# A change to a kernel

A Trainium2 kernel in Tile. Each change is traced through the code before it is run; then its result is given, and at the end why.

## The inputs

From the reference program:

~~~python
D_MODEL = 1024
BATCH = 1
SEQ = 256
DEPTH = 2
GRID_W = 64
CTX_LEN = 256
EPS = 1e-6
NA_HEAD_DIM = 64
NA_HEADS = D_MODEL // (2 * NA_HEAD_DIM)
NA_WIN_ROWS = 8
NA_WIN_COLS = 16
NA_W = NA_HEADS * NA_HEAD_DIM
GDN_HEAD_DIM = 128
GDN_HEADS = D_MODEL // (2 * GDN_HEAD_DIM)
GDN_W = GDN_HEADS * GDN_HEAD_DIM
GDN_CONV = 5
GDN_CHUNK = 64
EVEN_IN = 3 * NA_W + 4 * GDN_W + 4 * GDN_HEADS
EVEN_MIX = NA_W + GDN_W
MLA_V = 128
MLA_HEADS = D_MODEL // MLA_V
MLA_NOPE = 128
MLA_ROPE = 64
MLA_Q_RANK = 384
MLA_KV_RANK = 256
MLA_IN = MLA_Q_RANK + MLA_KV_RANK + MLA_ROPE
MLA_QBLOCK = 128
ROPE_THETA = 10000.0
PEER_KEYS = 128
PEER_EXPERTS = PEER_KEYS * PEER_KEYS
PEER_HEADS = 8
PEER_TOPK = 16
PEER_DKEY = 256
PEER_BLOCK = 128
N_EVEN = (DEPTH + 1) // 2
N_ODD = DEPTH // 2
CHUNK = 64
D_FF = 2816
CONV_W = D_MODEL
CONV_K = 3
CONV_GROUPS = 16
POOL_W = D_MODEL
POOL_WINDOWS = (2, 4, 8, 16)
POOL_GROUPS = len(POOL_WINDOWS)
POOL_GC = POOL_W // POOL_GROUPS
N_BRANCH = 2
def setup_inputs(seed=0):
    out = dict(first_inputs(seed))
    for name, value in second_inputs(seed + 1).items():
        if name != "x":
            out[name + "_2"] = value
    return out
def setup_inputs(seed=0):
    import zlib
    import numpy as np
    out = dict(_drawn_inputs(seed))
    spreads = {}
    factors = {'norm1_g': 4.111,
     'gdn_norm_g': 5.408,
     'na_rpb': 8.0,
     'mla_q_g': 8.0,
     'mla_kv_g': 8.0,
     'b_gate_2': 8.0,
     'b_pool_group_2': 6.739}
    for name, (base, spread) in spreads.items():
        noise = np.random.default_rng([zlib.crc32(name.encode()), seed]).standard_normal(out[name].shape)
        drawn = base * np.exp(spread * noise) if base else spread * noise
        out[name] = jnp.asarray(drawn.astype(out[name].dtype))
    for name, factor in factors.items():
        out[name] = (out[name] * factor).astype(out[name].dtype)
    return out
~~~

## The kernel

This version passes the check below. Parts that the changes do not touch are left out, as marked.

~~~python
import math
from contextlib import ExitStack, contextmanager
import numpy as np
import concourse.bass as bass
import concourse.tile as tile
from concourse import mybir
from concourse._compat import with_exitstack
F32 = mybir.dt.float32
F32R = mybir.dt.float32r
F16 = mybir.dt.float16
BF16 = mybir.dt.bfloat16
I32 = mybir.dt.int32
# ... lines 13 to 16 left out
P = 128
# ... lines 18 to 195 left out
def tile_blocks(ctx: ExitStack, tc: tile.TileContext, A, out, stop=None, dbg=None):
# ... lines 197 to 199 left out
    pps = ctx.enter_context(tc.tile_pool(name="ps", bufs=4, space=bass.MemoryType.PSUM))
    pdr = ctx.enter_context(tc.tile_pool(name="dr", bufs=1, space=bass.MemoryType.DRAM))
    scopes = [(base, {"H": 2, "T2": 4, "S": 24}, {"raw": (None, 0), "hl": (None, 0, 0)})]
    @contextmanager
    def phase(name, raw=0, hl=0, hw=1024, side="left", **tags):
        halt = False
        def pool(n):
            return tc.tile_pool(name=n, bufs=1, reuse_waits="tile", side=side)
        with pool(name + "w") as w, pool(name) as p:
            e = (p, tags, {"raw": (w, raw), "hl": (w, hl, hw)})
            scopes.append(e)
            try:
                yield
            except _Stop:
                halt = True
            scopes.remove(e)
        if halt:
            raise _Stop
    def stream(kind, skip=0):
        return [s[2][kind] for s in reversed(scopes) if s[2][kind][1]][skip]
    def T(tag, shape, dt=F32):
        uid[0] += 1
        for p, tags, _ in reversed(scopes):
            if tag in tags:
                return p.tile(shape, dt, tag=tag, name=f"t{uid[0]}", bufs=tags[tag])
        raise KeyError(tag)
    def const(shape, dt=F32, at=-1):
        uid[0] += 1
        return scopes[at][0].tile(shape, dt, tag=f"c{uid[0]}", name=f"c{uid[0]}", bufs=1)
    def PS(tag="b"):
        uid[0] += 1
        return pps.tile([P, 512], F32, tag=tag, name=f"p{uid[0]}")
# ... lines 232 to 237 left out
    def mm(o, l, r, first=True, last=True):
        nc.tensor.matmul(o, l, r, start=first, stop=last)
# ... lines 240 to 243 left out
    def tt(o, a, b, op, e=None):
        (e or nc.vector).tensor_tensor(o, a, b, op)
# ... lines 246 to 250 left out
    def stt(o, a, s, b, op0, op1):
        nc.vector.scalar_tensor_tensor(o, a, s, b, op0=op0, op1=op1)
    def f(ap):
        return ap.bitcast(F32)
    def load(src, n=2048, skip=0):
        uid[0] += 1
        w, raw = stream("raw", skip)
        t = w.tile([P, 2048], F32, tag="raw", name=f"w{uid[0]}", bufs=raw)
        nc.sync.dma_start(t[:, :n], src)
        return t
    def hl_part(raw, s, m, e=None):
        w, hl, hw = stream("hl")
        uid[0] += 1
        hi = w.tile([P, hw], F32R, tag="whi", name=f"wh{uid[0]}", bufs=hl)
        lo = w.tile([P, hw], F32R, tag="wlo", name=f"wl{uid[0]}", bufs=hl)
        i = nc.scalar.copy(hi[:, :m], raw[:, s : s + m])
        if pin[0]:
            tc.keep_in_program_order(i)
        tt(lo[:, :m], raw[:, s : s + m], f(hi[:, :m]), ALU.subtract, e)
        return hi, lo
    pin = [False]
    def feed(srcs, look):
        def parts():
            for src, n, e in srcs:
                raw = src() if callable(src) else load(src, n)
                hw = stream("hl")[2]
                for s in range(0, n, hw):
                    yield hl_part(raw, s, min(hw, n - s), e)
        it = parts()
        q = []
        def get():
            while len(q) <= look:
                p = next(it, None)
                if p is None:
                    break
                q.append(p)
            hi, lo = q.pop(0)
            return lambda s, w: (hi[:, s : s + w], lo[:, s : s + w])
        return get
    class Slab:
        def __init__(self, src, n=2048, gran=1024, e=None):
            raw = load(src, n)
            self.gran = gran
            self.parts = [hl_part(raw, s, min(gran, n - s), e) for s in range(0, n, gran)]
        def __call__(self, s, w):
            k, r = divmod(s, self.gran)
# ... lines 297 to 308 left out
    def split(dst, src):
        nc.scalar.copy(dst[0], src)
        tt(dst[1], src, f(dst[0]), ALU.subtract)
    def newton(v, n, scale, out_scale=1.0, v2=None):
# ... lines 313 to 315 left out
        else:
            stt(m, v, EPS, v2, ALU.add, ALU.add)
# ... lines 318 to 322 left out
        stt(t, t, -0.5 * c, y, ALU.mult, ALU.mult)
        stt(y, t, 1.5 * c, y, ALU.add, ALU.mult)
        tt(t, m, y, ALU.mult)
        tt(t, t, y, ALU.mult)
        stt(t, t, -10.0 / 3.0 * c**2, t, ALU.add, ALU.mult)
        stt(y, t, 5.0 * c**4, y, ALU.add, ALU.mult)
        return y
    def rstd_of(srcs, dim, scr):
        n = len(srcs)
        ss = T("S", [P, n])
        for k, s in enumerate(srcs):
            nc.scalar.activation(scr(k), s, AF.Square, accum_out=ss[:, k : k + 1])
        return newton(ss, n, 1.0 / dim)
    cst = const([P, C_N])
# ... lines 337 to 340 left out
    condT = const([P, 8, 2])
    nc.sync.dma_start(condT, A["cond"])
    n1 = const([P, 2, 8])
    n2 = const([P, 2, 8])
    nc.sync.dma_start(n1, A["n1"])
    nc.sync.dma_start(n2, A["n2"])
    sel2 = const([5, 2])
    nc.gpsimd.memset(sel2, 1.0)
    tt(sel2[:4, :], ident[:4, 0:2], ident[:4, 2:4], ALU.add)
    cact = const([P, 8, 2])
# ... lines 351 to 389 stand in the diff
            W = load(A["ada_w"][l, 2 * n + kh], 2048, kh)
# ... lines 391 to 413 stand in the diff
        return t
    def norm_T(srcs, dst, dim, xtag, groups=None, gain=None, at=0):
        n = len(srcs)
        xa = T(xtag, [P, n, dim])
        rs = rstd_of(srcs, dim, lambda k: xa[:, k, :])
        for k, s in enumerate(srcs):
            ts(xa[:, k, :], s, rs[:, k : k + 1], ALU.mult)
        w = n * P
        for j in range(dim // P):
            ps = PS("ab"[j % 2])
            for k in range(n):
                tp(ps[:, k * P : (k + 1) * P], xa[:, k, j * P : (j + 1) * P])
            h, o = dst[:, j, at * P : at * P + w]
            if gain is not None:
                g = gain[:, j : j + 1]
                nc.scalar.activation(h, ps[:, :w], AF.Copy, scale=g)
                stt(o, ps[:, :w], g, f(h), ALU.mult, ALU.subtract)
            else:
                tmp = T("T2", [P, 512])
                for c0, c1, s, b in groups(j):
                    nc.scalar.activation(tmp[:, c0:c1], ps[:, c0:c1], AF.Identity, bias=b, scale=s)
                nc.vector.tensor_copy(h, tmp[:, :w])
                tt(o, tmp[:, :w], f(h), ALU.subtract)
    def mod_tile(R, t, l, which, c, dst, xtag):
        ss = T("S", [P, 2])
        xa = T(xtag, [P, 1024])
        for n in range(2):
            ns = slice(n * 512, (n + 1) * 512)
            nc.scalar.activation(xa[:, ns], R[:, t, ns], AF.Square, scale=1.0 / 32, accum_out=ss[:, n : n + 1])
        rs = newton(ss[:, 0:1], 1, 1.0, 1.0, ss[:, 1:2])
        for n in range(2):
            ns = slice(n * 512, (n + 1) * 512)
            ts(xa[:, ns], R[:, t, ns], rs, ALU.mult)
# ... lines 447 to 449 left out
            tmp = T("T2", [P, 512])
            for j in range(4):
                sc = adaS[l][:, 2 * which + 1, 4 * n + j, c : c + 1]
                sh = adaS[l][:, 2 * which, 4 * n + j, c : c + 1]
# ... lines 454 to 456 left out
            tt(o, h4(tmp), f(h), ALU.subtract)
    def mod_groups(l, which, conds=(0, 1)):
        def g(j):
            sc, sh = adaS[l][:, 2 * which + 1, j, :], adaS[l][:, 2 * which, j, :]
            return [(256 * k, 256 * k + 256, sc[:, c : c + 1], sh[:, c : c + 1]) for k, c in enumerate(conds)]
        return g
    def proj_tok(wsrc, lhs, tiles, sink, nb=2, after=None, head=()):
        srcs = [lambda r=r: r for r in head] + [wsrc[i] for i in range(len(head), 2 * nb)]
        get = feed([(s, 2048, None) for s in srcs], 0)
        for n in range(nb):
            ws = [get() for _ in range(4)]
# ... lines 468 to 474 left out
    def stat_tile(ps, W, off, rhs, nk=8):
        for k in range(nk):
            mm3(ps, W(off + k * P, P), rhs[k] if isinstance(rhs, list) else rhs[:, k, :], k == 0, k == nk - 1)
    def softmax_rows(s, nk, mx, scale, tag="T2"):
# ... lines 479 to 482 left out
        nc.scalar.activation(p[:, :nk], s, AF.Exp, bias=nm, scale=scale, accum_out=sm)
        ri = T("S", [P, 1])
        nc.vector.reciprocal(ri, sm)
        ts(p[:, :nk], p[:, :nk], ri, ALU.mult)
        return p
    def h4(ap):
        return ap.rearrange("p (h d) -> p h d", d=P)
    def bc4(ap):
# ... lines 491 to 497 stand in the diff
        nc.sync.dma_start(cw, A["conv"])
        ones = const([P, P], F32, 1)
        nc.gpsimd.memset(ones, 1.0)
        rq = const([P, 16], F32, 1)
        gt = const([P, 4, 2, 2, 4], F32, 1)
        S3 = [P, 4, 2, 4]
        xg, e, z, z2, pl, g, be, t0, ngc, egc, kdc, bnd = (const(S3, F32, 1) for _ in range(12))
        al = const([P, 8], F32, 1)
        identb = const([P, P], BF16, 1)
        nc.gpsimd.tensor_copy(identb, ident)
        mneg = [const([P, 4, P], BF16, 1) for _ in range(2)]
        for d in range(2):
            tri = cst[:, None, C_TRI + d * P : C_TRI + (d + 1) * P].to_broadcast([P, 4, P])
# ... lines 511 to 513 left out
        def gates_head():
            for d in range(2):
                a = gdv[:, None, 8 + 4 * d : 12 + 4 * d].to_broadcast([P, 4, 4])
# ... lines 517 to 521 left out
        def gates():
# ... lines 523 to 540 left out
            stt(F(pl), F(pl), 2.0, F(z), ALU.mult, ALU.mult)
            ts(al, al, -1.0, ALU.mult)
            yield
            stt(F(g), F(xg), 0.0, F(pl), ALU.max, ALU.add)
            yield
            for d in range(2):
                tt(g[:, :, d, :], g[:, :, d, :], al[:, None, 4 * d : 4 * d + 4].to_broadcast([P, 4, 4]), ALU.mult)
            yield
        kt = T("T8", [P, 4, 512])
        qs = T("T8", [P, 4, 512])
# ... lines 551 to 553 left out
        with W1():
# ... lines 555 to 558 left out
            get = feed(srcs, 2)
            ps = PS()
            stat_tile(ps, get(), 0, hT)
            gr = T("T2", [16, 512])
            nc.scalar.copy(gr, ps[:16, :])
# ... lines 564 to 576 left out
            def conv_post(j, o):
                if j < 8:
                    sq = T("T2", [P, 512])
                    nc.scalar.activation(sq, o, AF.Square)
                    for t in range(4):
                        mm(ss[:, j * 4 + t : j * 4 + t + 1], sq[:, HS(t)], ones[:, 0:1])
                else:
# ... lines 584 to 586 left out
                    nc.scalar.copy(vk[:, :, HS(j - 8)], h4(pt))
            for j in range(12):
                W = get()
# ... lines 590 to 592 left out
                xp = T("G2", [P, 2, 260])
                nc.gpsimd.memset(xp[:, :, 0:2], 0.0)
                nc.gpsimd.memset(xp[:, :, 258:260], 0.0)
                nc.scalar.copy(xp[:, :, 2:258], ps.rearrange("p (s t) -> p s t", s=2))
                if j == 8:
                    kn = T("T8", [P, 4, 512])
                    vk = T("T8", [P, 4, 512])
# ... lines 600 to 608 left out
                ac = T("G2", [P, 2, 256])
                ts(ac, xp[:, :, 0:256], cw[:, j, 0:1], ALU.mult)
                for k in range(1, 5):
                    stt(ac, xp[:, :, k : k + 256], cw[:, j, k : k + 1], ac, ALU.mult, ALU.add)
                o = (qs, kt)[j // 4][:, j % 4, :] if j < 8 else T("G2", [P, 512])
                nc.scalar.activation(o, ac.rearrange("p s t -> p (s t)"), AF.Silu)
                post.append(lambda j=j, o=o: conv_post(j, o))
                if j > 0:
                    for _ in range(3):
                        next(gstep, None)
            knT = T("T8", [P, 4, 512])
            for j in range(8):
                W = get()
                ps = PS("ab"[j % 2])
# ... lines 623 to 668 left out
        def na_thread():
# ... lines 670 to 677 left out
            for hp in range(4):
# ... lines 679 to 684 left out
                for part in (1, 0):
                    nk = 2 if part == 0 else 4
# ... lines 687 to 732 left out
        def prep(t):
            U = T("H" if t < 2 else "U" if t == 2 else "T16", [P, 2, 4, 512])
# ... lines 735 to 752 left out
        def inv_thread(t):
# ... lines 754 to 758 left out
            U = [units[t, d] for d in D2]
# ... lines 760 to 778 left out
            for b in range(1, 7):
# ... lines 780 to 788 left out
                for d in D2:
# ... lines 790 to 792 left out
                    tt(U[d][2], U[d][2], pp, ALU.subtract)
# ... lines 794 to 800 left out
        def chain_pre(us):
            wk = {}
            for t, d in us:
                kg = T("G2", [P, 512])
                tt(h4(kg), h4(kn[:, t, :]), bc4(egc[:, t, d, :]), ALU.mult, nc.gpsimd)
                pw = PS("a")
                for h in range(4):
                    mm(pw[:, HS(h)], kg[:, HS(h)], units[t, d][2][:, HS(h)])
                wk[t, d] = T("G2", [P, 512])
                nc.scalar.activation(wk[t, d], pw, AF.Copy, scale=-1.0)
            return wk
        def chain(us, wk, last=False):
            first = wk is None
            us_, kes = {}, {}
            for t, d in us:
                PP = units[t, d][2]
                pu = PS("a")
                for h in range(4):
                    mm(pu[:, HS(h)], PP[:, HS(h)], vk[:, t, HS(h)], True, first)
                    if not first:
                        mm(pu[:, HS(h)], wk[t, d][:, HS(h)], state[d][:, HS(h)], False, True)
                u = us_[t, d] = T("G2", [P, 512])
                tt(h4(u), h4(pu), bc4(be[:, t, d, :]), ALU.mult)
            sn = {}
            for t, d in us:
                if last:
                    break
                ke = kes[t, d] = T("G2", [P, 512])
# ... lines 829 to 832 left out
            if not first:
                for t, d in us:
                    pq = PS("a")
                    for h in range(4):
                        mm(pq[:, HS(h)], qs[:, h, HS(t)], state[d][:, HS(h)])
# ... lines 838 to 840 left out
                    else:
                        qd = T("G2", [P, 512])
# ... lines 843 to 845 left out
            for t, d in us:
# ... lines 847 to 849 left out
                for h in range(4):
                    mm(pe[:, HS(h)], kes[t, d][:, HS(h)], us_[t, d][:, HS(h)])
# ... lines 852 to 856 left out
            for t, d in us:
                po = PS("a")
                for h in range(4):
                    mm(po[:, HS(h)], units[t, d][3][:, HS(h)], us_[t, d][:, HS(h)])
                if t not in oacc:
                    oacc[t] = units[t, d][0]
                    nc.scalar.copy(oacc[t], po)
                else:
                    tt(oacc[t], oacc[t], po, ALU.add)
            yield
        yT = []
        def gdn_out(ts_):
            n = len(ts_)
            m = T("S", [P, 4 * n])
            for k, t in enumerate(ts_):
                scr = T("G2", [P, 512])
# ... lines 873 to 883 left out
            for k, t in enumerate(ts_):
                gzt = T("G2", [P, 512])
                nc.sync.dma_start(gzt, gz[:, t, :])
                yb = T("G2", [P, 512])
# ... lines 888 to 891 left out
            if not yT:
                yT.append(Pair("H", [P, 8, 512]))
            for k, t in enumerate(ts_):
# ... lines 895 to 897 left out
                split(yT[0][:, 4:8, HS(t)], h4(pt))
            yield
        def chain_thread():
            while not ready >= {0, 1}:
                yield
            yield from chain([(0, 0), (1, 1)], None)
            wk = chain_pre([(1, 0), (0, 1)])
            yield
            yield from chain([(1, 0), (0, 1)], wk)
            yield from gdn_out([0, 1])
            while not na_done[0]:
                yield
            for hp in range(4):
                split(yT[0][:, hp, :], yN[:, hp, :])
                yield
            while not ready >= {2, 3}:
                yield
            wk = chain_pre([(2, 0), (3, 1)])
            wk.update(chain_pre([(3, 0), (2, 1)]))
            yield
            yield from chain([(2, 0), (3, 1)], wk)
            yield from chain([(3, 0), (2, 1)], wk, True)
            yield from gdn_out([2, 3])
# ... lines 921 to 933 stand in the diff
                    if th in live and next(th, "end") == "end":
                        live = [x for x in live if x is not th]
                        if th is ad:
                            head = [load(A["w_o0"][q]) for q in range(2)]
        if dbg is not None and "yT" in dbg:
            with phase("tapy", T16=1):
                y = T("T16", [P, 8, 512])
                for k in range(8):
                    tt(y[:, k, :], f(yT[0].hi[:, k, :]), f(yT[0].lo[:, k, :]), ALU.add)
                tap("yT", y)
        done("gdn")
        return yT[0], head
    def residual(R, g_of, wsrc, yT, tiles, after=None, head=()):
        def sink(n, t, ps):
            ns = slice(n * 512, (n + 1) * 512)
            y = T("T2", [P, 512])
            tt(y, ps, g_of(t)[:, ns], ALU.mult)
            tt(R(t)[:, ns], R(t)[:, ns], y, ALU.add)
        proj_tok(wsrc, yT, tiles, sink, 2, after, head)
    i16 = cst[:, C_I16 : C_I16 + 16]
    def peer(l, hT, nt, gd, ud, npre):
# ... lines 955 to 961 stand in the diff
        iota = const([P, P, 8], F16)
        nc.gpsimd.iota(iota, [[1, P], [0, 8]], base=0, channel_multiplier=0, allow_small_or_imprecise_dtypes=True)
        i1T, i2T, ghT, glH = (const([P, Tn], F16) for _ in range(4))
        glT = const([P, Tn])
        v16 = T("T4", [P, nt, 8, 2, 16])
        x16 = T("T4", [P, nt, 8, 2, 16], U32)
        sk = T("T8", [P, 2048])
        nc.sync.dma_start(sk, A["psk"][l])
        def scores(j, qy):
            ps = PS("a")
            for t in range(nt):
                mm(ps[:, HS(t)], qy[:, HS(t)], sk[:, HS(j)])
            S = T("T2", [P, 512])
            nc.scalar.copy(S[:, :Tn], ps[:, :Tn])
            for t in range(nt):
# ... lines 977 to 984 left out
        def put(j, src):
            nonlocal prev
            qy = T("T2", [P, 512])
            nc.scalar.copy(qy[:, :Tn], src)
# ... lines 989 to 991 left out
        if nt == 4:
            Ws = [Slab(A["pq"][l, s]) for s in range(2)]
            pss = [PS() for _ in range(4)]
# ... lines 995 to 1001 left out
        else:
            for j, ps in enumerate(pairs_by_token([A["pq"][l, 0], A["pq"][l, 1]], hT)):
# ... lines 1004 to 1011 left out
        def router(t):
            xf = T("T1", [P, 2, 16, 8], F16)
            nc.gpsimd.tensor_copy(xf.rearrange("p q a h -> p h q a"), x16[:, t])
            cd = T("T2", [P, 8, 64])
            s1, s2 = v16[:, t, :, 0, :], v16[:, t, :, 1, :]
            tt(cd[:, :, 0:16], s1[:, :, 0:1].to_broadcast([P, 8, 16]), s2, ALU.add)
            for a0, a1, w, o in ((1, 4, 8, 16), (4, 8, 4, 40), (8, 16, 1, 56)):
                na = a1 - a0
                tt(
                    cd[:, :, o : o + na * w].rearrange("p h (a b) -> p h a b", b=w),
                    s1[:, :, a0:a1, None].to_broadcast([P, 8, na, w]),
                    s2[:, :, None, 0:w].to_broadcast([P, 8, na, w]),
# ... lines 1024 to 1027 left out
            cd2 = T("T2", [P, 8, 64])
# ... lines 1029 to 1038 left out
            tt(ga, cv, cv[:, :, 0:1].to_broadcast([P, 8, 16]), ALU.subtract)
# ... lines 1040 to 1044 left out
            tt(gk, gk, sm[:, None, :].to_broadcast([P, 16, 8]), ALU.mult)
            W8 = T("T2", [P, 4, P])
# ... lines 1047 to 1051 left out
            tt(bv, c, m, ALU.subtract)
            stt(av, c, 32.0, av, ALU.is_ge, ALU.add)
            stt(av, c, 40.0, av, ALU.is_ge, ALU.add)
            tt(m, av, m, ALU.add)
            stt(bv, av, -8.0, bv, ALU.mult, ALU.add)
            ts(av, c, 44.0, ALU.is_ge)
            for th in (48.0, 52.0, 56.0):
                stt(av, c, th, av, ALU.is_ge, ALU.add)
            tt(m, av, m, ALU.add)
            stt(bv, av, -4.0, bv, ALU.mult, ALU.add)
            ts(av, c, 16.0, ALU.is_ge)
            tt(sel[:, 0, :], av, m, ALU.add)
            stt(sel[:, 1, :], av, -16.0, bv, ALU.mult, ALU.add)
            for k in range(2):
                yield
                oh = T("T4", [P, 16, P], F16)
                tt(oh, sel[:, k, None, :].to_broadcast([P, 16, P]), iota16, ALU.is_equal)
                o4 = oh.rearrange("p a (k h) -> p a k h", h=8)
                tt(o4, o4, xf[:, k, :, None, :].to_broadcast([P, 16, 16, 8]), ALU.mult)
# ... lines 1071 to 1078 left out
            nc.scalar.copy(i1T[:, HS(t)], pt[:, HS(0)])
            nc.scalar.copy(i2T[:, HS(t)], pt[:, HS(1)])
            nc.scalar.activation(ghT[:, HS(t)], pt[:, HS(2)], AF.Copy, scale=GSC)
            stt(glT[:, HS(t)], pt[:, HS(2)], GSC, ghT[:, HS(t)], ALU.mult, ALU.subtract)
            nc.gpsimd.tensor_copy(glH[:, HS(t)], glT[:, HS(t)])
        iota16 = const([P, 16, P], F16)
        nc.gpsimd.tensor_copy(
            iota16.rearrange("p a (b c) -> p a b c", c=8), iota[:, 0:16, None, :].to_broadcast([P, 16, 16, 8])
        )
        st = [None]
        def gbuild(gb):
            tb, g2 = divmod(gb, 4)
# ... lines 1091 to 1093 left out
            oh = T("T8", [P, 4, P, 8], F16)
            def bt(k):
                return k[:, None, t0 : t0 + 8].to_broadcast([P, P, 8])
# ... lines 1097 to 1104 left out
            for q in range(2):
                ps = PS("ab"[q])
                for r in range(4):
                    k = 4 * q + r
                    mm(ps[:, HS(r)], oh[:, 1, :, k], oh[:, 2, :, k], True, False)
                    mm(ps[:, HS(r)], oh[:, 1, :, k], oh[:, 3, :, k], False, True)
# ... lines 1111 to 1114 left out
            if g2 == 3:
                nc.sync.dma_start(gd[tb], st[0].rearrange("p a b -> p (a b)"))
        def ahead():
            part = None
            for c, k in pre.items():
                for e in range(4):
                    if e % 2 == 0:
                        raw = load(A["pu"][l, 2 * c + e // 2])
# ... lines 1123 to 1128 left out
        def u_ahead():
            it = next(gen, None)
# ... lines 1131 to 1137 left out
            nc.sync.dma_start(ud[k, :, e * Tn : (e + 1) * Tn], a)
        late = 16 // nt
        rate = (4 * npre - late) / (16 * nt + 6) * 1.0001
# ... lines 1141 to 1146 left out
        for _ in router(0):
            fill(1.0)
        for t in range(nt):
            nxt = router(t + 1) if t + 1 < nt else iter(())
            for k in range(16):
                fill(1.0)
                gbuild(16 * t + k)
                if k % 2:
                    next(nxt, None)
            for _ in nxt:
# ... lines 1157 to 1163 stand in the diff
        acc = None
        HG = {}
        pv4 = {}
        def u_part(c, s):
            if s == 0:
                HG[c] = T(big, [P, 4, 2, Tn], F32R)
                HG[c, "g"] = T("T8" if nt == 4 else "T4", [P, ntb, P])
                nc.sync.dma_start(HG[c, "g"], gd[:, :, HS(c)].rearrange("b p e -> p b e"))
            if c not in pre:
                W = Slab(A["pu"][l, 2 * c + s])
            elif s == 0:
                HG[c, "a"] = load(ud[pre[c]], 4 * Tn)
            for e in range(2):
                k = 2 * s + e
                if c in pre:
                    a = HG[c, "a"][:, k * Tn : (k + 1) * Tn]
                else:
                    ps = PS()
                    stat_tile(ps[:, :Tn], W, e * 1024, hT)
                    a = T("T2", [P, 512])[:, :Tn]
                    nc.scalar.activation(a, ps[:, :Tn], AF.Gelu)
                av = a.rearrange("p (b t) -> p b t", t=32)
                tt(av, av, HG[c, "g"][:, :, k * 32 : (k + 1) * 32], ALU.mult)
                split((HG[c][:, k, 0, :], HG[c][:, k, 1, :]), a)
        def v_part(c, hf, acc):
            v_tiles(c, hf, acc, Slab(A["pv"][l, 2 * c + hf]), range(nt))
        def v_tiles(c, hf, acc, W, tiles):
            for t in tiles:
                if nt == 4:
                    ps = PS("a")
                elif c == 0:
                    ps = pv4[t, hf] = PS("a")
                else:
                    ps = pv4[t, hf]
                for k in range(4):
                    mm3(
# ... lines 1200 to 1202 left out
                        k == 0 and (nt == 4 or c == 0),
                        k == 3 and (nt == 4 or c == 31),
                    )
                if nt == 4:
                    o = acc[:, t, hf * 512 : (hf + 1) * 512]
                    if c == 0:
                        nc.vector.tensor_copy(o, ps)
# ... lines 1210 to 1225 stand in the diff
                v_tiles(31, hf, acc, Ws[hf], [t])
        if nt == 4:
            return lambda t, n: acc[:, t, n * 512 : (n + 1) * 512]
        return lambda t, n: pv4[t, n]
    def peer_add(R, g_of, y, tiles):
        for t in tiles:
            for n in range(2):
                ns = slice(n * 512, (n + 1) * 512)
                w = T("T2", [P, 512])
                tt(w, y(t, n), g_of(t)[:, ns], ALU.mult)
                tt(R(t)[:, ns], R(t)[:, ns], w, ALU.add)
    def front():
        levb = const([P, 14, P], BF16)
        with phase("W3", 2):
            return front_body(levb)
    def front_body(levb):
        pin[0] = True
        W1 = phase("W1", 0, 4)
        W1.__enter__()
        with phase("A0", 2, T16=2):
            R = T("T16", [P, 4, 1024])
            for n in range(2):
                ada_direct(0, n)
# ... lines 1249 to 1255 stand in the diff
            nc.sync.dma_start(lf, A["cst"][:, C_LEV:].rearrange("p (n c) -> p n c", c=P))
            nc.gpsimd.tensor_copy(levb, lf)
            tap("h0", f(hT.hi))
            done("h0")
        @contextmanager
        def inner():
# ... lines 1262 to 1268 stand in the diff
            gb = []
            def after():
                nc.sync.dma_start(R, A["x"])
                gb.extend(gate_b(0, 2, c) for c in range(2))
            residual(lambda t: R[:, t, :], lambda t: gb[t // 2], A["w_o0"], yT, range(4), after, head)
            tap("xm0", R)
            done("xm0")
            nc.sync.dma_start(rd, R)
            pin[0] = False
            h2 = Pair("H", [P, 8, 512])
# ... lines 1279 to 1291 stand in the diff
            nc.sync.dma_start(R, rd)
            gb = [gate_b(0, 5, c, "T4") for c in range(2)]
            for t in range(4):
                peer_add(lambda t: R[:, t, :], lambda t: gb[t // 2], y, [t])
                mod_tile(R, t, 1, 0, t // 2, hT, "T4")
            tap("xl0", R)
            done("xl0")
            for tiles, src, kt, w, c0 in ((range(4), A["mwa"], 3, 320, 384), ((2, 3), A["mwb"], 2, 384, 0)):
                n = 8 * w
                ws = []
                for s in range(0, n, kt * w):
                    m = min(kt * w, n - s)
                    ws.append(hl_part(load(src[:, s : s + m], m), 0, m))
                for i, t in enumerate(tiles):
                    ps = PS("ab"[i % 2])
                    for k in range(8):
                        hi, lo = ws[k // kt]
                        o = k % kt * w
                        mm3(ps[:, :w], hT[:, k, HS(t)], (hi[:, o : o + w], lo[:, o : o + w]), k == 0, k == 7)
                    nc.scalar.copy(pm[:, t, c0 : c0 + w], ps[:, :w])
# ... lines 1312 to 1321 stand in the diff
        nc.sync.dma_start(qg, A["mqg"])
        nc.sync.dma_start(kg, A["mkg"])
        cq = Pair("Q4", [P, 3, 256])
        ckv = Pair("K4", [P, 2, 512])
        norm_T([pm[:, t, 384:640] for t in range(4)], ckv, 256, "T4", None, kg)
        norm_T([pm[:, t, :384] for t in (2, 3)], cq, 384, "T4", None, qg)
        def do_rope(dst, src, t, nh):
            c = rope[:, t, None, 0:64].to_broadcast([P, nh, 64])
            tt(dst, src, c, ALU.mult)
            tmp = T("T2", [P, 512])[:, : nh * 64].rearrange("p (h c) -> p h c", c=64)
            for q in range(2):
                for r in range(2):
                    a = slice(q * 32 + r * 16, q * 32 + r * 16 + 16)
                    b = slice(q * 32 + (1 - r) * 16, q * 32 + (1 - r) * 16 + 16)
                    tt(
                        tmp[:, :, a],
                        src[:, :, b],
                        rope[:, t, None, 64 + a.start : 64 + a.stop].to_broadcast([P, nh, 16]),
# ... lines 1340 to 1344 left out
        W = Slab(A["muk"])
        for c in range(8):
            ps = PS("ab"[c % 2])
            for k in range(2):
                mm3(ps, W(c * 256 + k * P, P), ckv[:, k, :], k == 0, k == 1)
            nc.scalar.copy(kn[:, c, :], ps)
        krT = const([P, 512])
        pt = PS()
        for t in range(4):
            kr = T("T2", [P, 2, 64])
            src = pm[:, t, None, 640:704]
# ... lines 1356 to 1361 left out
        nc.scalar.copy(krT, pt)
        W = Slab(A["muqr"], 1536, 512)
        qrT = const([P, 4, 256])
        raws = []
        for t in range(2):
# ... lines 1367 to 1369 left out
            raw = T("T2", [P, 8, 64])
            nc.scalar.copy(raw, ps.rearrange("p (h c) -> p h c", c=64))
            raws.append(raw)
        qn = T("T8", [P, 8, 256])
        for s in range(2):
            W = Slab(A["muq"][s], 1536, 768)
            for c in range(4):
                ps = PS("ab"[c % 2])
                for k in range(3):
                    mm3(ps[:, :256], W(c * 384 + k * P, P), cq[:, k, :], k == 0, k == 2)
                nc.scalar.copy(qn[:, 4 * s + c, :], ps[:, :256])
        for t in range(2):
            qr = T("T2", [P, 8, 64])
            do_rope(qr, raws[t], t, 8)
# ... lines 1384 to 1386 left out
            nc.scalar.copy(qrT[:, :, HS(t)], h4(pt))
        W = Slab(A["muv"])
        for n in range(2):
            for t in range(4):
                ps = PS("ab"[t % 2])
                for k in range(2):
                    mm3(ps, ckv[:, k, HS(t)], W(n * 1024 + k * 512, 512), k == 0, k == 1)
# ... lines 1394 to 1400 stand in the diff
            for qt in range(2):
                ps = PS()
                mm(ps, qn[:, h, HS(qt)], kn[:, h, :], True, False)
                mm(ps, qrT[r, h // 2, HS(qt)], krT[r, :], False, True)
                mx = T("S", [P, 1])
                nc.vector.tensor_reduce(mx, ps, AX.X, ALU.max)
                p.append(softmax_rows(ps, 512, mx, scale, "P2"))
            return p
        def attend(h, p):
            PT = T("T4", [P, 4, 256])
            for qt in range(2):
# ... lines 1412 to 1414 left out
                nc.scalar.copy(PT[:, :, HS(qt)], h4(pt))
            py = PS("a")
            for k in range(4):
                mm(py[:, :256], vt[:, k, HS(h)], PT[:, k, :], k == 0, k == 3)
            split(yT[:, h, :], py[:, :256])
        with phase("C2", P2=4):
# ... lines 1421 to 1436 stand in the diff
        def sink(n, t, ps):
            ns = slice(n * 512, (n + 1) * 512)
            y = T("T2", [P, 512])
            tt(y, ps, g[:, ns], ALU.mult)
            tt(X[:, t, ns], X[:, t, ns], y, ALU.add)
            if n == 1:
                mod_tile(X, t, 1, 1, 1, h2, "T4")
        proj_tok(A["mwo"], yT, range(2), sink)
        tap("xm1", X)
        done("xm1")
        return X, h2
    def peer1(X, h2):
        gd = pdr.tile([8, P, 4096], F32, tag="gd1", name="gd1")
        ud = pdr.tile([12, P, 1024], F32, tag="ud1", name="ud1")
        dense = peer(1, h2, 2, gd, ud, 12)
        with phase("D2", T8=4, T4=4):
            y = dense()
            ctx.enter_context(phase("E", side="right", T8=2, T4=3))
            g = gate_b(1, 5, 1)
            pre = const([P, 6, 8])
            nc.sync.dma_start(pre, A["pre"])
            return first_edge(X, y, g, pre), pre
    def first_edge(X, y, g, pre):
        pg = post(6)
        hT = Pair("T8", [P, 8, 256])
        for t in range(2):
            ss = T("S", [P, 2])
            for n in range(2):
                ns = slice(n * 512, (n + 1) * 512)
                w = T("T2", [P, 512])
                tt(w, y(t, n), g[:, ns], ALU.mult)
                tt(X[:, t, ns], X[:, t, ns], w, ALU.add)
                sq = T("T2", [P, 512])
# ... lines 1470 to 1473 left out
            stt(X[:, t, :], X[:, t, :], rs, pg, ALU.mult, ALU.mult)
            if dbg is not None and "xf" in dbg:
                nc.sync.dma_start(dbg["xf"][:, t, :], X[:, t, :])
            pre_tile(X, t, 0, pre, hT)
# ... lines 1478 to 1480 left out
    def post(k):
        t = T("T4", [P, 1024])
        nc.sync.dma_start(t, A["post"][k : k + 1, :].to_broadcast([P, 1024]))
        return t
    def pre_tile(X, t, k, pre, hT, ss=None):
        if ss is None:
            ss = T("S", [P, 2])
            for n in range(2):
                sq = T("T2", [P, 512])
# ... lines 1490 to 1493 left out
        xa = T("T4", [P, 1024])
        for n in range(2):
# ... lines 1496 to 1500 left out
            for j in range(4):
                g = pre[:, k, 4 * n + j : 4 * n + j + 1]
                h, o = hT[:, 4 * n + j, HS(t)]
                nc.scalar.activation(h, ps[:, HS(j)], AF.Copy, scale=g)
                stt(o, ps[:, HS(j)], g, f(h), ALU.mult, ALU.subtract)
    def edge(X, y, k, half, pre):
        pg = post(k)
        hT = Pair("T8", [P, 8, 256]) if k < 5 else None
        for t in range(2):
            ss, s2 = T("S", [P, 2]), T("S", [P, 2])
            for n in range(2):
                sq = T("T2", [P, 512])
                nc.scalar.activation(sq, y(t, n), AF.Square, scale=1.0 / 32, accum_out=ss[:, n : n + 1])
            rs = newton(ss[:, 0:1], 1, 1.0, 0.5 if half else 1.0, ss[:, 1:2])
            for n in range(2):
                ns = slice(n * 512, (n + 1) * 512)
                w = T("T2", [P, 512])
                stt(w, y(t, n), rs, pg[:, ns], ALU.mult, ALU.mult)
                tt(X[:, t, ns], X[:, t, ns], w, ALU.add)
                if hT is not None:
                    sq = T("T2", [P, 512])
# ... lines 1522 to 1524 left out
            if hT is not None:
                pre_tile(X, t, k + 1, pre, hT, s2)
# ... lines 1527 to 1531 left out
        ps = PS()
# ... lines 1533 to 1535 left out
    def pairs_by_token(srcs, hT):
        Ws = [Slab(src, e=nc.gpsimd) for src in srcs]
        z = {}
        for t in range(2):
            for q, W in enumerate(Ws):
                ps = token_tile(W, hT, t)
                z[q, t] = T("T2", [P, 256])
                nc.scalar.copy(z[q, t], ps[:, :256])
# ... lines 1544 to 1549 left out
    def ffn(X, l, k, pre, hT):
        w = 2 * l + k
        acc = {(t, n): None for t in range(2) for n in range(2)}
        def gated(pg, pu, n):
            a = T("T2", [P, 256])[:, :n]
# ... lines 1555 to 1557 left out
        def up(s):
# ... lines 1559 to 1562 left out
            ap = T("A2", [P, 2, 256], F32R)
            split((ap[:, 0, :], ap[:, 1, :]), gated(pg[:, :256], pu[:, :256], 256))
            return ap
        def up_tokens(slabs):
            Ws = [Slab(A["fgu"][w, s], e=nc.gpsimd) for s in slabs]
            at = {}
# ... lines 1569 to 1594 left out
        with phase(f"F{w}", A2=6):
# ... lines 1596 to 1605 left out
            return edge(X, lambda t, n: acc[t, n], 3 * l + 2 * k, True, pre)
    def hybrid(X, l, pre, hv, gaT, hT):
        with phase(f"Y{l}", C8=4, P2=4, X2=2):
            return hybrid_body(X, l, pre, hv, gaT, hT)
    def hybrid_body(X, l, pre, hv, gaT, hT):
        cnt = const([P, 4, 256])
# ... lines 1612 to 1616 left out
        def cv_post(i, pc, pv):
            cs = T("T2", [P, 256])
            nc.scalar.copy(cs, pc)
# ... lines 1620 to 1622 left out
            ac = T("T2", [P, 256])
            ts(ac, u[:, 0:256], hvc(16, i), ALU.mult)
            stt(ac, u[:, 1:257], hvc(24, i), ac, ALU.mult, ALU.add)
            stt(ac, u[:, 2:258], hvc(32, i), ac, ALU.mult, ALU.add)
            return ac
        def bp_post(i, ac, pb, pp):
# ... lines 1629 to 1633 left out
            nc.scalar.copy(prev[:, 16:], pp)
# ... lines 1635 to 1640 left out
            dd = T("T2", [P, 256])
            tt(dd, prev[:, 16:], cnt[:, g, :], ALU.mult)
            tt(dd, dd, p0[:, 16:], ALU.subtract)
# ... lines 1644 to 1651 left out
        ac = cv_post(0, next(pcs), next(pcs))
        bp_post(0, ac, next(pcs), next(pcs))
# ... lines 1654 to 1666 left out
        pT = Pair("T8", [P, 8, 256])
        W = Slab(A["hpg"][l])
        for g in range(4):
            for co in range(2):
                ps = PS("ab"[co])
# ... lines 1672 to 1680 left out
                tmp = T("T2", [P, 256])
# ... lines 1682 to 1684 left out
        for s in range(4):
            Wc = Slab(A["hco"][l, s])
            pcs = []
            for c in range(2):
                ps = PS("ab"[c])
                stat_tile(ps[:, :256], Wc, c * 1024, cT)
                ya = T("T2", [P, 256])
# ... lines 1692 to 1694 left out
            for c in range(2):
                ps = PS("ab"[c])
                stat_tile(ps[:, :256], Wp, c * 1024, pT)
                yp = T("T2", [P, 256])
# ... lines 1699 to 1705 left out
        return edge(X, lambda t, n: res[t, n], 3 * l + 1, False, pre)
    def second(X, y=None):
        hv = const([P, 2, 56])
        nc.sync.dma_start(hv, A["hv"])
        if y is None:
            pre = const([P, 6, 8])
            nc.sync.dma_start(pre, A["pre"])
            hT = Pair("T8", [P, 8, 256])
            for t in range(2):
                pre_tile(X, t, 0, pre, hT)
        else:
            hT, pre = y
        gaT = T("H", [P, 2, 8, 256])
        for l in range(2):
            hT = ffn(X, l, 0, pre, hT)
            tap(f"f1_{l}", X)
            hT = hybrid(X, l, pre, hv, gaT, hT)
            tap(f"mx_{l}", X)
            hT = ffn(X, l, 1, pre, hT)
            tap(f"f2_{l}", X)
    rd = pdr.tile([P, 4, 1024], F32, tag="rd", name="rd")
    try:
        if stop == "second":
            X = T("H", [P, 2, 1024])
            nc.sync.dma_start(X, A["xf_in"])
            ctx.enter_context(phase("G", 3, 5, side="right"))
            ctx.enter_context(phase("E", side="right", T8=2, T4=3))
# ... lines 1733 to 1741 stand in the diff
    except _Stop:
        pass
def kernel(**inputs):
    import concourse.bacc as _bacc
    import concourse.tile as _tile
    from concourse.bass_utils import run_bass_kernel_spmd as _run
    arrays = _layout({k: np.asarray(v) for k, v in inputs.items()})
    nc = _bacc.Bacc("TRN2", target_bir_lowering=False, num_devices=1)
    A = {
# ... lines 1751 to 1759 left out
~~~

## The check

Each version is built for the chip and then run in the instruction-level simulator with its race detector on. The run must end, and the outputs must be finite and agree with the reference within bounds. A version can fail by a data race, a semaphore race, a deadlock, NaN or inf, wrong values, a read of memory that it has not written, or a refusal by the build. The simulator fills memory that was never written with NaN and refuses most reads of bytes that still belong to an earlier tile. Tile gives a tile its slot at its first write; tiles of one tag take their slots in the order in which the code first writes them, while other ready work may be reordered; a deadlock over slots is found when the kernel is built.

## Change 1, to the kernel above

~~~diff
--- before.py
+++ after.py
@@ -351,39 +351,48 @@
     nc.scalar.activation(cact, condT, AF.Silu)
     ada_d = [pdr.tile([2, 6144], F32, tag=f"ada{l}", name=f"ada{l}") for l in range(2)]
     adaS = [const([P, 4, 8, 2]) for _ in range(2)]
-    def ada_cond(at):
-        c = const([P, 156], F32R, at)
-        nc.gpsimd.memset(f(c), 0.0)
-        c4 = c[:, :32].rearrange("p (k c) -> p k c", c=4)
-        nc.scalar.copy(c4[:, :, 0:2], cact)
-        tt(c4[:, :, 2:4], cact, f(c4[:, :, 0:2]), ALU.subtract)
-        return c
-    def ada_out(l, n, ps, split_cond, tag):
-        row = T(tag, [5, 512])
-        if split_cond:
-            nc.scalar.copy(row[:4], ps[:4])
+    ones1 = const([P, 3])
+    nc.gpsimd.memset(ones1, 1.0)
+    nc.gpsimd.memset(ones1[:, 1:2], 0.0)
+    def ada_put(l, n, po, c0):
+        v, hf = divmod(n, 2)
+        s = {0: 0, 1: 1, 3: 2, 4: 3}[v]
+        o = adaS[l][:, s, hf * 4 : hf * 4 + 4, c0:]
+        i = po[:, :8].rearrange("p (a b) -> p a b", b=2)[:, :, c0:]
+        if s in (1, 3):
+            g = (n1, n2)[s // 2][:, l, hf * 4 : hf * 4 + 4, None].to_broadcast([P, 4, 2 - c0])
+            stt(o, i, 1.0, g, ALU.add, ALU.mult)
         else:
-            nc.gpsimd.memset(row, 0.0)
-            nc.scalar.copy(row[:2], ps[:2])
-        nc.sync.dma_start(row[4:5, :], A["ada_b"][l : l + 1, n * 512 : (n + 1) * 512])
-        v, hf = divmod(n, 2)
-        po = PS()
-        if v in (2, 5):
-            mm(po[:2, :], sel2, row)
-            ro = T(tag, [2, 512])
-            nc.scalar.copy(ro, po[:2, :])
-            nc.sync.dma_start(ada_d[l][:, n * 512 : (n + 1) * 512], ro)
-        else:
-            for q in range(4):
-                mm(po[:, 2 * q : 2 * q + 2], row[:, q * P : (q + 1) * P], sel2)
-            s = {0: 0, 1: 1, 3: 2, 4: 3}[v]
-            o = adaS[l][:, s, hf * 4 : hf * 4 + 4, :]
-            i = po[:, :8].rearrange("p (a b) -> p a b", b=2)
-            if s in (1, 3):
-                g = (n1, n2)[s // 2][:, l, hf * 4 : hf * 4 + 4, None].to_broadcast([P, 4, 2])
-                stt(o, i, 1.0, g, ALU.add, ALU.mult)
+            nc.vector.tensor_copy(o, i)
+    def ada_thread(blocks, acc_tag, row_tag, raws):
+        for l, n, c0 in blocks:
+            acc = T(acc_tag, [P, 2, 512])
+            nc.gpsimd.memset(acc[:, c0:, :], 0.0)
+            for c in range(c0, 2):
+                nc.sync.dma_start(acc[0:1, c, :], A["ada_b"][l : l + 1, n * 512 : (n + 1) * 512])
+            for k, w in enumerate(raws(l, n)):
+                for c in range(c0, 2):
+                    stt(acc[:, c, :], w, cact[:, k, c : c + 1], acc[:, c, :], ALU.mult, ALU.add)
+                if k % 2:
+                    yield
+            v = n // 2
+            po = PS()
+            if v in (2, 5):
+                m = 2 - c0
+                if c0:
+                    mm(po[:1, :], ones1[:, 0:1], acc[:, 1, :])
+                else:
+                    mm(po[:2, :], ones1[:, 0:2], acc[:, 0, :], True, False)
+                    mm(po[:2, :], ones1[:, 1:3], acc[:, 1, :], False, True)
+                ro = T(row_tag, [2, 512])
+                nc.scalar.copy(ro[:m], po[:m, :])
+                nc.sync.dma_start(ada_d[l][c0:, n * 512 : (n + 1) * 512], ro[:m])
             else:
-                nc.vector.tensor_copy(o, i)
+                for q in range(4):
+                    for c in range(c0, 2):
+                        mm(po[:, 2 * q + c : 2 * q + c + 1], acc[:, c, HS(q)], ones1[:, 0:1])
+                ada_put(l, n, po, c0)
+            yield
     def ada_direct(l, n):
         ps = PS()
         for kh in range(2):
@@ -391,23 +400,14 @@
             for k in range(4):
                 k8 = kh * 4 + k
                 mm(ps[:2], cact[:, k8, :], W[:, k * 512 : (k + 1) * 512], k8 == 0, k8 == 7)
-        ada_out(l, n, ps, False, "T2")
-    def ada_thread(blocks, condR, tag):
-        get = feed([(A["ada_w"][l, 2 * n + q], 2048, None) for l, n in blocks for q in range(2)], 1)
-        nk = stream("hl")[2] // 512
-        for l, n in blocks:
-            ps = PS()
-            for q in range(8 // nk):
-                W = get()
-                for k in range(nk):
-                    k8 = nk * q + k
-                    c = condR[:, 4 * k8 : 4 * k8 + P]
-                    h, o = W(k * 512, 512)
-                    mm(ps, c, h, k8 == 0, False)
-                    mm(ps, c, o, False, k8 == 7)
-                if q == 8 // nk - 1:
-                    ada_out(l, n, ps, True, tag)
-                yield
+        row = T("T2", [5, 512])
+        nc.gpsimd.memset(row, 0.0)
+        nc.scalar.copy(row[:2], ps[:2])
+        nc.sync.dma_start(row[4:5, :], A["ada_b"][l : l + 1, n * 512 : (n + 1) * 512])
+        po = PS()
+        for q in range(4):
+            mm(po[:, 2 * q : 2 * q + 2], row[:, q * P : (q + 1) * P], sel2)
+        ada_put(l, n, po, 0)
     def gate_b(l, v, c, tag="T4"):
         t = T(tag, [P, 1024])
         nc.sync.dma_start(t, ada_d[l][c : c + 1, v * 1024 : (v + 1) * 1024].to_broadcast([P, 1024]))
@@ -491,7 +491,7 @@
         return ap[:, :, None].to_broadcast([P, 4, P])
     def HS(h):
         return slice(h * P, (h + 1) * P)
-    def even_mixer(hT, condR, levb, W1):
+    def even_mixer(hT, levb, W1):
         gdv = const([P, 144], F32, 1)
         nc.sync.dma_start(gdv, A["gdv"].to_broadcast([P, 144]))
         cw = const([P, 12, 5], F32, 1)
@@ -921,13 +921,18 @@
         def then(*gens):
             for gn in gens:
                 yield from gn
-        with phase("A2", 0, 3, 512, T8=1, U=1, T4=3, S0=2, S1=2, G2=10):
+        with phase("A2", AD=2, T8=1, U=1, T4=3, S0=2, S1=2, G2=10):
             yN = T("T8", [P, 4, 512])
             for t in (egc, kdc, bnd):
                 nc.scalar.activation(F(t), F(t), AF.Exp)
-            ab = [(0, n) for n in range(4, 12)] + [(1, n) for n in range(4)]
+            def raws(l, n):
+                for kh in range(2):
+                    w = load(A["ada_w"][l, 2 * n + kh])
+                    for k in range(4):
+                        yield w[:, k * 512 : (k + 1) * 512]
+            ab = [(0, n, 0) for n in range(4, 10)]
             i0, i1 = then(inv_thread(0), inv_thread(2)), then(inv_thread(1), inv_thread(3))
-            na, ad, ch = na_thread(), ada_thread(ab, condR, "G2"), chain_thread()
+            na, ad, ch = na_thread(), ada_thread(ab, "AD", "G2", raws), chain_thread()
             live = [i0, na, ad, na, ad, ch, i1, na, ad, na]
             while live:
                 for th in list(live):
@@ -955,7 +960,7 @@
         pre = {(2 * k + 1) * 32 // (2 * npre): k for k in range(npre)}
         with phase(f"R{l}", T16=2 if nt == 4 else 1, T8=2 if nt == 4 else 3, T4=3, T1=6, TG=1, M=4, UA=2):
             peer_route(l, hT, nt, gd, ud, pre)
-        return lambda: peer_dense(l, hT, nt, gd, ud, pre)
+        return lambda side=(): peer_dense(l, hT, nt, gd, ud, pre, iter(side))
     def peer_route(l, hT, nt, gd, ud, pre):
         Tn = nt * P
         npre = len(pre)
@@ -1157,7 +1162,7 @@
                 pass
         for _ in range(late + 1):
             u_ahead()
-    def peer_dense(l, hT, nt, gd, ud, pre):
+    def peer_dense(l, hT, nt, gd, ud, pre, side):
         Tn = nt * P
         big = "T16" if nt == 4 else "T8"
         ntb = Tn // 32
@@ -1210,16 +1215,16 @@
                     else:
                         tt(o, o, ps, ALU.add)
         for c in range(32):
-            if c < 32:
-                u_part(c, 0)
+            u_part(c, 0)
             if c == 1 and nt == 4:
                 acc = T("T16", [P, 4, 1024])
-            if 0 < c < 32:
+            if c > 0:
                 v_part(c - 1, 0, acc)
-            if c < 32:
-                u_part(c, 1)
-            if 0 < c < 32:
+                next(side, None)
+            u_part(c, 1)
+            if c > 0:
                 v_part(c - 1, 1, acc)
+                next(side, None)
         Ws = [Slab(A["pv"][l, 62 + hf]) for hf in range(2)]
         for t in range(nt):
             for hf in range(2):
@@ -1249,7 +1254,6 @@
             nc.sync.dma_start(R, A["x"])
             for n in range(2, 4):
                 ada_direct(0, n)
-            condR = ada_cond(0)
             hT = Pair("H", [P, 8, 512])
             norm_T([R[:, k, :] for k in range(4)], hT, D, "T16", mod_groups(0, 0))
             lf = T("T16", [P, 14, P])
@@ -1262,7 +1266,7 @@
             with phase("A1", G2=8):
                 yield
             W1.__exit__(None, None, None)
-        yT, head = even_mixer(hT, condR, levb, inner)
+        yT, head = even_mixer(hT, levb, inner)
         ctx.enter_context(phase("G", 3, 5, side="right"))
         with phase("A3", T4=2):
             R = T("T16", [P, 4, 1024])
@@ -1279,13 +1283,20 @@
             for t in range(4):
                 mod_tile(R, t, 0, 1, t // 2, h2, "T8")
             tap("h2_0", f(h2.hi))
-            return h2, condR
+            return h2
     def peer0(h2):
         gd = pdr.tile([16, P, 4096], F32, tag="gd", name="gd0")
         ud = pdr.tile([12, P, 2048], F32, tag="ud", name="ud0")
         dense = peer(0, h2, 4, gd, ud, 12)
         with phase("B2", T16=4, T8=2, T4=4):
-            y = dense()
+            def raws(l, n):
+                for q in range(4):
+                    w = T("T4", [P, 1024])
+                    nc.sync.dma_start(w, A["ada_w"][l, 2 * n + q // 2, :, q % 2 * 1024 : (q % 2 + 1) * 1024])
+                    for k in range(2):
+                        yield w[:, k * 512 : (k + 1) * 512]
+            ab = [(0, 10, 0), (0, 11, 0)] + [(1, n, n > 3) for n in range(12)]
+            y = dense(ada_thread(ab, "T4", "T2", raws))
             hT = Pair("T16", [P, 8, 512])
             R = T("H", [P, 4, 1024])
             pm = T("H", [P, 4, 704])
@@ -1312,10 +1323,10 @@
             tap("pm", pm)
             done("pm")
         return R, pm
-    def mla(R, pm, condR):
+    def mla(R, pm):
         with phase("C", T16=2, T8=3, T4=3, Q4=2, K4=2):
-            return mla_body(R, pm, condR)
-    def mla_body(R, pm, condR):
+            return mla_body(R, pm)
+    def mla_body(R, pm):
         rope = const([P, 2, P])
         nc.sync.dma_start(rope, A["rope"].rearrange("p (t c) -> p t c", t=2))
         qg, kg = const([P, 3]), const([P, 2])
@@ -1394,7 +1405,6 @@
                 nc.vector.tensor_copy(vt[:, t, n * 512 : (n + 1) * 512], ps)
         yT = Pair("T8", [P, 8, 256])
         scale = 192.0**-0.5
-        ad = ada_thread([(1, n) for n in range(4, 12)], condR, "T2")
         def scores(h):
             r = slice(64 * (h % 2), 64 * (h % 2) + 64)
             p = []
@@ -1421,16 +1431,10 @@
             prev = None
             for h in range(8):
                 p = scores(h)
-                for _ in range(2):
-                    next(ad, None)
                 if prev is not None:
                     attend(h - 1, prev)
-                for _ in range(2):
-                    next(ad, None)
                 prev = p
             attend(7, prev)
-            for _ in ad:
-                pass
         X = R[:, 2:4, :]
         g = gate_b(1, 2, 1)
         h2 = Pair("H", [P, 8, 256], True)
@@ -1733,9 +1737,9 @@
             second(X)
         else:
             with phase("A", T16=1, T8=5):
-                h2, condR = front()
+                h2 = front()
             R, pm = peer0(h2)
-            X, h2 = mla(R, pm, condR)
+            X, h2 = mla(R, pm)
             y = peer1(X, h2)
             done("xf")
             second(X, y)
~~~

### Trace

1. The hunks in diff order.
 - Setup: `ada_cond` and `ada_out` go. New are `ones1` ([P,3], columns 1,0,1), `ada_put`, and an `ada_thread` that accumulates on the Vector engine into `acc` [P,2,512].
 - `ada_direct`: the row, bias and matmul code is inlined, ending in `ada_put(l, n, po, 0)`.
 - `even_mixer`: the `condR` argument goes.
 - Phase A2: the hl stream (3 slots of 512) goes, tag AD=2 comes. `ab` shrinks to `(0, n, 0)` for n in 4..9.
 - `peer` and `peer_dense`: a `side` iterator is advanced by `next(side, None)`.
 - `front`: `condR` goes.
 - `peer0`: `side` is an `ada_thread` over 14 blocks, tags T4 and T2.
 - `mla`: `ad` is removed with its two `next` loops and its `for _ in ad: pass`.
 - The call sites drop `condR`.

2. Arithmetic of the new accumulation. The former sum over k8 ran in PSUM. Now `stt(acc[:, c, :], w, cact[:, k, c : c + 1], acc[:, c, :], ALU.mult, ALU.add)` adds w·cact for k = 0..7 per partition. The matmul with ones then sums over partitions. Partition 0 starts at the bias and the others at 0 from the memset, so the bias enters once. In A2, `w[:, k * 512 : (k + 1) * 512]` for kh = 0, 1 gives the eight k in the order `ada_direct` uses. In peer0, q = 0..3 takes `q // 2` as the half and `q % 2 * 1024` as the offset, with two slices each: again eight in the same order. The values are right.

3. The gate matmuls. `ones1[:, 0:2]` is (1,0) and `ones1[:, 1:3]` is (0,1). The first, with start set, writes row 0 = sum of acc 0 and row 1 = 0. The second accumulates 0 into row 0 and the sum of acc 1 into row 1. Both write the same columns and quadrant, so by the Trainium skill's PSUM page the second adds. For c0 = 1, only `po[:1, :]` is written and only `ro[:1]` is copied and stored to `ada_d[l][1:, ...]`. This is consistent.

4. The non-gate matmuls. `mm(po[:, 2 * q + c : 2 * q + c + 1], acc[:, c, HS(q)], ones1[:, 0:1])` writes one column each with start set. Clearing has_written bits does not clear data, and nothing accumulates here, so the earlier columns stand. For c0 = 1 the even columns are never written; does `ada_put` read them? It slices `[:, :, c0:]`, which is columns 1, 3, 5, 7 only. Closed. `HS` is defined later in the same enclosing function but before any thread runs.

5. Operands. The GpSimd memsets are on SBUF. The Vector `stt` has all its tensors in SBUF starting at partition 0. In `ada_put`, `stt` has one PSUM tensor, `i`; `g` is SBUF. ScalarE copies PSUM to SBUF. Nothing here is illegal. `n > 3` is a bool used as a slice start and in `range`; in Python it indexes as 0 or 1.

6. Phase A2 resources. With hl gone, does anything in A2 still ask for it? Among the printed lines, only the former `ada_thread` fed hl there; `chain`, `gdn_out` and `split` do not. The printed user of raw is `load`, which finds the two slots of W3. Each raw tile is finished before the second next one is needed. AD adds 2 × 4 KiB against the removed 3 × 2 × 2 KiB, so space shrinks. The thread is run until `live` is empty, so all six blocks complete.

7. Readers after A2. `gate_b(0, 2, c)` needs (0,4) and (0,5): done in A2. `mod_tile(R, t, 0, 1, ...)` needs adaS[0] slots 2 and 3, from n = 6..9: done. Gate v = 5 of layer 0 (n = 10, 11) and all of layer 1 now depend on `side`.

8. Slots in B2. T4=4 must carry `acc` plus the `w` tiles. `acc` lives through its block while four `w` tiles pass in turn, each dying after two slices. At nt = 4 the dense code keeps its `g` in T8, and no printed dense line takes T4. The next block's `acc` follows the last reads of the former. No slot cycle is visible. `po` uses tag b and the v tiles use tag a; both have 4 buffers.

9. Does `side` finish? Count the yields of one block: `if k % 2: yield` fires at k = 1, 3, 5, 7, which is 4, and the trailing `yield` after the output makes 5. The list `[(0, 10, 0), (0, 11, 0)] + [(1, n, n > 3) for n in range(12)]` has 14 blocks. Completing the last output takes the 70th `next`.

10. Count the `next` calls. In `for c in range(32)` both stand under `if c > 0`. Trip c = 0 makes none, c = 1 makes numbers 1 and 2, c = 16 makes 31 and 32, and c = 31 makes 61 and 62. The total is 62. So 60 calls finish blocks 0..11, the last being (1, 9). Calls 61 and 62 take block 12, which is (1, 10), to k = 1 and then k = 3. It stops there, before `po`. Block 13, (1, 11), never starts.

11. Is there a drain elsewhere? After the loop come `Ws = [...]`, the `v_tiles(31, ...)` loops and the returns; no `next` on `side`. In `peer0`, `y = dense(ada_thread(...))` keeps no name for the generator, and the following lines go straight to `hT`, `R`, `pm`. The old `for _ in ad: pass` in `mla_body` is removed with nothing in its place. `peer1` calls `dense()` with an empty side. These stretches are printed without a gap, so nothing finishes blocks 12 and 13.

12. Which reads are served? `gate_b(0, 5, c, "T4")` needs blocks 0 and 1: done by call 10. `mod_tile(R, t, 1, 0, ...)` needs (1, 0..3): done by call 30. `gate_b(1, 2, 1)` reads row 1, from (1,4) and (1,5): done by call 40. `mod_tile(X, t, 1, 1, 1, ...)` reads c = 1 of slots 2 and 3, from (1, 6..9): done by call 60. The c0 = 1 narrowing leaves no printed reader of row 0.

13. The unserved read. `g = gate_b(1, 5, 1)` in `peer1` loads `ada_d[1][1:2, 5120:6144]`. Its only writers would be (1,10) and (1,11), columns 5120..5631 and 5632..6143. Neither store is ever issued, so all 1024 values are unwritten DRAM, which the simulator fills with NaN. `first_edge` then does `tt(w, y(t, n), g[:, ns], ALU.mult)` and adds `w` to X, so X is NaN and `second(X, y)` carries it to the output. The tile `ada1` is written at other columns, and the bytes belong to no earlier tile as far as the lines show.

14. Weighing. The accumulation, slots and PSUM use close. The generator is 8 advances short on every schedule, because the counts are fixed when the code is traced. The layer 1 gate of the second residual is read without having been written. The failure should show as NaN from that gate; a report naming the unwritten read itself is the near alternative.

Verdict before the run: it produces NaN or inf (chance of passing: 3 in 100).

### Result

The version produced NaN or inf.

~~~text
NonfiniteError: ada1_77 has 131072 nan elements, 100%
~~~

## Trying a fix

Steps 10 to 13 found this. The message's `ada1_77` is `ada_d[1]`, and its 131072 elements are the 128 × 1024 of `gate_b(1, 5, 1)`, 100% NaN because blocks (1, 10) and (1, 11) are never stored. `peer_dense` has to exhaust `side` while B2 is still open.

~~~diff
--- before.py
+++ after.py
@@ -1226,4 +1226,6 @@
                 v_part(c - 1, 1, acc)
                 next(side, None)
+        for _ in side:
+            pass
         Ws = [Slab(A["pv"][l, 62 + hf]) for hf in range(2)]
         for t in range(nt):
~~~

The 62 advances in the loop leave 8 of 70, and the drain takes them, so (1, 10) and (1, 11) store row 1 of columns 5120 to 6143 before `gate_b(1, 5, 1)`. It uses the same T4, T2 and tag b slots as before and adds no space. The empty `side` of `peer1` ends at once. The remaining risk is a later fault that the NaN stop hid, above all in what follows in `first_edge`. Chance of passing: 90 in 100.

The patched version passed the check.

The pass confirms that draining `side` ends the fault; the patched version was not run on a chip. This is a cure: both missing stores are now issued. The last eight advances stand after the loop in the code, not between its parts. "`peer_dense` has to exhaust `side`" is too strong: `peer0` could name the generator and drain it after `y = dense(...)`. The run does not show how close the slots of T4 come to their limit.

## Why change 1 failed

The deciding rule, that a generator runs only as far as it is advanced, is Python's; the counts come from the code. Before the change, `for _ in ad: pass` in `mla_body` made sure that the layer 1 blocks of n = 4 to 11 ran to their end, however many advances the head loop had made. A chip would be harmed too (not run): no instruction writes those bytes, so the gate would multiply by whatever DRAM held.

The trace in hindsight. The forecast was right. Step 10 decided it, against the yields counted in step 9, and both counts hold on recount. Step 12's call numbers 10, 30, 40 and 60 hold as well. The 100% in the message confirms step 13: both halves of the gate were unwritten, not one. The message stops at the read of `ada1`, so the spread through X to the output in step 13 was not shown. Step 6 rested on printed lines only, with part of A2 left out. The pass of the patched version settles, for the simulator, the doubts on T4 slots (step 8), the gate matmuls (step 3) and the skipped even columns (step 4).

To carry over. When work moves into a generator that another loop advances by `next(side, None)`, count its yields against the calls over the whole loop, guarded trips included, and, if the calls fall short of work that a later read needs, check that a drain stands before that read.
